# A change to a kernel

A Trainium2 kernel in Tile for eight cores. Each change is traced through the code before it is run; then its result is given, and at the end why.

## The inputs

From the reference program:

~~~python
D_MODEL = 2048
BATCH = 1
SEQ = 256
DEPTH = 1
N_MIXERS = 2
EXPAND = 2
BRANCH_WIDTH = EXPAND * D_MODEL
SC_WIDTH = 3
LRU_CONV_WIDTH = 4
LRU_HEAD_DIM = 256
LRU_HEADS = BRANCH_WIDTH // LRU_HEAD_DIM
RGLRU_C = 8.0
N_CONV_LAYERS = (DEPTH + 1) // N_MIXERS
N_LRU_LAYERS = DEPTH // N_MIXERS
EPS = 1e-6
kernel_name = "hybrid_shortconv_rglru_adaln"
_drawn_inputs = setup_float32
def setup_float32(seed: int = 0) -> dict:
    key = jax.random.key(0)
    ks = jax.random.split(key, 24)
    D, E, H, Dh = D_MODEL, BRANCH_WIDTH, LRU_HEADS, LRU_HEAD_DIM
    nA, nB = N_CONV_LAYERS, N_LRU_LAYERS
    f32 = jnp.float32
    n = lambda k, shape, s: jax.random.normal(k, shape, f32) * s
    x = jax.random.normal(ks[0], (BATCH, SEQ, D), f32)
    c = jax.random.normal(ks[1], (BATCH, D), f32)
    norm_g = 1.0 + n(ks[2], (DEPTH, D), 0.02)
    ada_w = n(ks[3], (DEPTH, D, 3 * D), 0.5 * D ** -0.5)
    ada_b = n(ks[4], (DEPTH, 3 * D), 0.02)
    sc_w_in = n(ks[5], (nA, D, 4 * E), D ** -0.5)
    sc_conv_w = n(ks[6], (nA, SC_WIDTH, E), SC_WIDTH ** -0.5)
    sc_w_out = n(ks[7], (nA, E, D), E ** -0.5)
    lru_w_in = n(ks[8], (nB, D, 2 * E), D ** -0.5)
    lru_conv_w = n(ks[9], (nB, LRU_CONV_WIDTH, E), LRU_CONV_WIDTH ** -0.5)
    lru_conv_b = n(ks[10], (nB, E), 0.02)
    lru_w_a = n(ks[11], (nB, H, Dh, Dh), Dh ** -0.5)
    lru_b_a = n(ks[12], (nB, H, Dh), 0.02)
    lru_w_x = n(ks[13], (nB, H, Dh, Dh), Dh ** -0.5)
    lru_b_x = n(ks[14], (nB, H, Dh), 0.02)
    a_pow_c = jax.random.uniform(ks[15], (nB, E), f32, minval=0.9, maxval=0.999)
    a0 = a_pow_c ** (1.0 / RGLRU_C)
    lru_lambda = jnp.log(a0) - jnp.log1p(-a0)
    lru_w_out = n(ks[16], (nB, E, D), E ** -0.5)
    final_g = 1.0 + n(ks[17], (D,), 0.02)
    return {
        "x": x, "c": c, "norm_g": norm_g, "ada_w": ada_w, "ada_b": ada_b,
        "sc_w_in": sc_w_in, "sc_conv_w": sc_conv_w, "sc_w_out": sc_w_out,
        "lru_w_in": lru_w_in, "lru_conv_w": lru_conv_w, "lru_conv_b": lru_conv_b,
        "lru_w_a": lru_w_a, "lru_b_a": lru_b_a, "lru_w_x": lru_w_x, "lru_b_x": lru_b_x,
        "lru_lambda": lru_lambda, "lru_w_out": lru_w_out, "final_g": final_g,
    }
def setup_float32(seed=0):
    import zlib
    import numpy as np
    out = dict(_drawn_inputs(seed))
    spreads = {}
    factors = {'norm_g': 5.944, 'ada_b': 2.767, 'final_g': 2.829}
    for name, (base, spread) in spreads.items():
        noise = np.random.default_rng([zlib.crc32(name.encode()), seed]).standard_normal(out[name].shape)
        drawn = base * np.exp(spread * noise) if base else spread * noise
        out[name] = __import__('jax').numpy.asarray(drawn.astype(out[name].dtype))
    for name, factor in factors.items():
        out[name] = (out[name] * factor).astype(out[name].dtype)
    return out
def setup_inputs():
    return {k: jnp.asarray(v).astype(jnp.bfloat16) for k, v in setup_float32(0).items()}
~~~

## The kernel

This version passes the check below.

~~~python
import ml_dtypes
import numpy as np
from concourse import bass, mybir
from concourse.libnrt import PhysicalAddress
from concourse.replica_groups import get_dma_mask_from_physical, logical_to_physical_core_id
BF = mybir.dt.bfloat16
F32 = mybir.dt.float32
ALU = mybir.AluOpType
AF = mybir.ActivationFunctionType
GROUPS = [list(range(8))]
D, S, E = 2048, 256, 4096
KT = D // 128
EPS = 1e-6
CHUNKS = [(0, 4), (4, 8), (8, 12), (12, 16)]
ADA_AFTER = [1, 5, 8]
IN_FLIGHT = 1100 << 10
ALL = ("core_a", "core_b", "hbm")
def input_shard_spec():
    return {
        "c": (None, ALL),
        "ada_w": (None, ALL, None),
        "sc_conv_w": (None, None, ALL),
    }
def kernel(tc, ins, outs):
    nc = tc.nc
    out = outs[0]
    V, A, P, T, SP = nc.vector, nc.scalar, nc.gpsimd, nc.tensor, nc.sync
    bf = lambda a: np.asarray(a, dtype=ml_dtypes.bfloat16)
    r = np.arange(32)
    sel2_d = nc.inline_tensor(bf(r[:, None] % 2 == np.arange(2)[None, :]), name="t_sel2")
    with (
        tc.sbuf_pool(name="sb", bufs=1) as sb,
        tc.psum_pool(name="ps", bufs=1) as ps,
        tc.manual_schedule(),
    ):
        def bank(i, shape, dtype=F32, name=None):
            return ps.tile(shape, dtype, name=name or f"bank{i}", tag=f"b{i}")
        c_rows = sb.tile([2, 128], BF, name="c_rows")
        par_rows = sb.tile([60, 128], BF, name="par_rows")
        ident = sb.tile([128, 128], BF, name="ident")
        identf = sb.tile([128, 128], F32, name="identf")
        onesf = sb.tile([128, 128], F32, name="onesf")
        sel2 = sb.tile([32, 2], BF, name="sel2")
        ones_r = sb.tile([16, 128], BF, name="ones_r")
        fg_row = sb.tile([1, D], BF, name="fg_row")
        zeros = sb.tile([128, 512], BF, name="zeros")
        x_in = [sb.tile([128, D], BF, name=f"x_in{t}", tag=f"x_in{t}") for t in range(2)]
        ada_t = [sb.tile([128, 2, 2, (k1 - k0) * 128], BF, name=f"ada{i}", tag=f"ada{i}") for i, (k0, k1) in enumerate(CHUNKS)]
        adag = sb.tile([128, 2, D], BF, name="adag")
        w_t = [[sb.tile([128, 4, 256], BF, name=f"w{h}_{k}") for k in range(KT)] for h in range(2)]
        cv_t = [sb.tile([128, S + 2], F32, name=f"cv{i}") for i in range(2)]
        modall = [sb.tile([32, (k1 - k0) * 128], BF, name=f"modall{i}") for i, (k0, k1) in enumerate(CHUNKS)]
        gall = sb.tile([16, D], BF, name="gall")
        gb_row = sb.tile([1, D], BF, name="gb_row")
        wo_t = [sb.tile([128, 8, 256], BF, name=f"wo{e}") for e in range(4)]
        yall = [sb.tile([128, 8, S], BF, name=f"yall{e}") for e in range(4)]
        ssall = [sb.tile([128, 9], F32, name=f"ssall{t}") for t in range(2)]
        every = [sb.tile([128, 8, 256], BF, name=f"every{t}") for t in range(2)]
        V.memset(zeros[:], 0.0)
        for t in range(2):
            V.memset(ssall[t][:, 8:9], EPS)
        V.memset(onesf[:], 1.0)
        V.memset(ones_r[:], 1.0)
        P.memset(ident[:], 1.0)
        P.affine_select(out=ident[:], in_=ident[:], compare_op=ALU.is_equal, fill=0.0, base=0,
                        pattern=[[-1, 128]], channel_multiplier=1)
        P.affine_select(out=identf[:], in_=onesf[:], compare_op=ALU.is_equal, fill=0.0, base=0,
                        pattern=[[-1, 128]], channel_multiplier=1)
        for i in range(2):
            P.memset(cv_t[i][:, 0:2], 0.0)
        queue = []
        def load(dst, src, limit=True):
            i = SP.dma_start(out=dst, in_=src)
            size = 2 * int(np.prod(dst.shape))
            queue.append((i, size))
            total = 0
            for j in range(len(queue) - 1, -1, -1):
                total += queue[j][1]
                if limit and total > IN_FLIGHT:
                    tc.add_manual_dep(i.ins, queue[j][0].ins.name,
                                      mybir.DependencyInfo(mybir.DependencyClass.Sync, mybir.DependencyReason.DATA),
                                      reason="few loads in flight")
                    break
            return i
        ada = ins["ada_w"][0].rearrange("d (s f) -> d s f", s=3)
        wout = ins["sc_w_out"][0].rearrange("(r e p) d -> p e r d", r=8, e=4)
        win = ins["sc_w_in"][0].rearrange("(k p) (g e) -> p k g e", p=128, g=4)
        def load_ada(i, limit=True):
            k0, k1 = CHUNKS[i]
            for kk in range(2):
                load(ada_t[i][:, kk], ada[kk * 128:(kk + 1) * 128, 0:2, k0 * 128:k1 * 128], limit)
        def load_x(t, c0, c1):
            load(x_in[t][:, c0:c1], ins["x"][0, t * 128:(t + 1) * 128, c0:c1], False)
        A.dma_start(out=c_rows[:], in_=ins["c"][0].rearrange("(k p) -> k p", p=128))
        A.dma_start(out=par_rows[28:60], in_=ins["ada_b"][0, 0:2 * D].rearrange("(k p) -> k p", p=128))
        A.preload_act_table(AF.Silu)
        load_x(0, 0, 1024)
        load_ada(0, False)
        load_x(0, 1024, 2048)
        load_x(1, 0, 1024)
        load_x(1, 1024, 1536)
        load_x(1, 1536, 2048)
        P.dma_start(out=par_rows[0:16], in_=ins["norm_g"][0].rearrange("(k p) -> k p", p=128))
        P.dma_start(out=par_rows[16:28], in_=ins["sc_conv_w"][0].rearrange("t (j p) -> (t j) p", p=128))
        P.dma_start(out=sel2[:], in_=sel2_d[:])
        load(gb_row[:], ins["ada_b"][0:1, 2 * D:3 * D], False)
        load(fg_row[:], ins["final_g"][:].unsqueeze(0), False)
        pid = SP.partition_id()
        def load_w(h, k):
            return load(w_t[h][k][:], win[:, k, :, bass.ds(pid * 512 + h * 256, 256)])
        with tc.collective(
            replica_groups=GROUPS,
            shared_outs=[t[:] for t in (*modall, gall, *yall, *ssall, *every)],
            sems=16,
        ) as cc:
            slots = iter(cc.sems)
            pe_pid = T.partition_id()
            def exchange(dst, src, **how):
                sem = next(slots)
                inc = cc.remote_dma_broadcast_einops(dst, src, remote_sem=sem, **how)
                cc.wait_inc(sem, inc, acquire=[dst])
            warm = bank(0, [128, 512], name="warm")
            def keep_warm(n):
                for _ in range(n):
                    T.matmul(warm[:], lhsT=zeros[:, 0:128], rhs=zeros[:], start=True, stop=True)
            keep_warm(3)
            cT = bank(6, [128, 2], name="cT")
            T.matmul(cT[:], lhsT=c_rows[:], rhs=ident[0:2, 0:2], start=True, stop=True)
            sc = sb.tile([128, 2, 32], BF, name="sc")
            A.activation(out=sc[:], in_=cT[:].unsqueeze(2).to_broadcast([128, 2, 32]), func=AF.Silu)
            A.preload_act_table(AF.Sqrt)
            Gc = sb.tile([128, KT], F32, name="Gc")
            SHc = sb.tile([128, KT], F32, name="SHc")
            parT = sb.tile([128, 60], F32, name="parT")
            ab1 = sb.tile([128, 16], F32, name="ab1")
            def mod_rows(i):
                k0, k1 = CHUNKS[i]
                n = (k1 - k0) * 128
                row = sb.tile([128, n], BF, name=f"modrow{i}", tag="modrow", bufs=2)
                parts = 1 if i else 2
                m = n // parts
                for part in range(parts):
                    pr = bank(6 + part, [128, m], name=f"mrow{i}_{part}")
                    for kk in range(2):
                        for s in range(2):
                            j = kk * 2 + s
                            mm = T.matmul(pr[32 * j:32 * j + 32, :], lhsT=sc[:, kk, :], rhs=ada_t[i][:, kk, s, part * m:(part + 1) * m],
                                          start=True, stop=True)
                    if part:
                        V.tensor_copy(out=row[:, part * m:(part + 1) * m], in_=pr[:])
                    else:
                        A.activation(out=row[:, 0:m], in_=pr[:], func=AF.Copy)
                exchange(modall[i][:], row[0::32, :], repeat="R p f -> S (R p) f")
                return mm
            def load_weights(after):
                w = 0
                for i, before in enumerate(ADA_AFTER + [KT], 1):
                    while w < before:
                        dma = load_w(0, w)
                        if w == 0:
                            tc.add_manual_dep(dma.ins, after.ins.name,
                                              mybir.DependencyInfo(mybir.DependencyClass.Sync, mybir.DependencyReason.DATA),
                                              reason="behind the first exchange")
                        w += 1
                    if i < len(CHUNKS):
                        load_ada(i)
                for k in range(4):
                    load_w(1, k)
                for kk in range(2):
                    for c0 in (0, 1024):
                        load(adag[:, kk, c0:c0 + 1024], ada[kk * 128:(kk + 1) * 128, 2, c0:c0 + 1024])
                for k in range(4, KT):
                    load_w(1, k)
                for e in (3, 0, 1, 2):
                    for rr in (0, 4):
                        load(wo_t[e][:, rr:rr + 4], wout[:, e, rr:rr + 4, bass.ds(pid * 256, 256)])
            mt = {}
            def mod_cols(i, coefs=True):
                k0, k1 = CHUNKS[i]
                mt[i] = bank(7, [128, k1 - k0, 2], name=f"mt{i}")
                for j in range(k1 - k0):
                    T.matmul(mt[i][:, j, :], lhsT=modall[i][:, j * 128:(j + 1) * 128], rhs=sel2[:], start=True, stop=True)
                if coefs:
                    mod_coefs(i)
            def mod_coefs(i):
                k0, k1 = CHUNKS[i]
                V.tensor_tensor(out=Gc[:, k0:k1], in0=mt[i][:, :, 1], in1=ab1[:, k0:k1], op=ALU.add)
                V.tensor_tensor(out=SHc[:, k0:k1], in0=mt[i][:, :, 0], in1=parT[:, 28 + k0:28 + k1], op=ALU.add)
                V.tensor_tensor(out=Gc[:, k0:k1], in0=Gc[:, k0:k1], in1=parT[:, k0:k1], op=ALU.mult)
            ss = sb.tile([128, 2, 9], F32, name="ss")
            V.memset(ss[:], 0.0)
            V.memset(ss[:, :, 8:9], EPS)
            junk = [sb.tile([128, 1024], BF, name=f"junk{i}") for i in range(2)]
            ms = sb.tile([128, 2], F32, name="ms")
            rstd = sb.tile([128, 2], F32, name="rstd")
            xT = [sb.tile([128, 4, S], BF, name=f"xT{i}", tag=f"xT{i}") for i in range(4)]
            px = [bank(2 + i, [128, 4, S], BF, name=f"px{i}") for i in range(4)]
            pieces = {0: 0, 1: 0}
            def squares(eng, t, c0, c1):
                i = pieces[t]
                pieces[t] = i + 1
                x, acc = x_in[t][:, c0:c1], ss[:, t, i:i + 1]
                if eng is A:
                    A.activation(out=junk[0][:, 0:c1 - c0], in_=x, func=AF.Square, scale=D ** -0.5, accum_out=acc)
                else:
                    V.scalar_tensor_tensor(out=junk[1][:, 0:c1 - c0], in0=x, scalar=1.0 / D, in1=x, op0=ALU.mult, op1=ALU.mult, accum_out=acc)
            def cols(t):
                return slice(t * 128, (t + 1) * 128)
            def turn(t, hh):
                for k in range(8 * hh, 8 * hh + 8):
                    T.transpose(px[k // 4][:, k % 4, cols(t)], x_in[t][:, k * 128:(k + 1) * 128], ident[:])
            def take(eng, t, kg):
                if eng is A:
                    A.activation(out=xT[kg][:, :, cols(t)], in_=px[kg][:, :, cols(t)], func=AF.Copy)
                else:
                    V.tensor_copy(out=xT[kg][:, :, cols(t)], in_=px[kg][:, :, cols(t)])
            Rs = sb.tile([128, S], F32, name="Rs")
            def row_scale(t):
                V.tensor_reduce(out=ms[:, t:t + 1], in_=ss[:, t], axis=mybir.AxisListType.X, op=ALU.add)
                V.reciprocal(out=ms[:, t:t + 1], in_=ms[:, t:t + 1])
                A.activation(out=rstd[:, t:t + 1], in_=ms[:, t:t + 1], func=AF.Sqrt)
                T.matmul(R[:, cols(t)], lhsT=rstd[:, t:t + 1].to_broadcast([128, 128]), rhs=identf[:], start=True, stop=True)
            hT = [sb.tile([128, S], BF, name=f"h{k}") for k in range(KT)]
            def norm(kg, j0, j1, scale, c=slice(0, S)):
                V.tensor_tensor(out=xT[kg][:, j0:j1, c], in0=xT[kg][:, j0:j1, c],
                                in1=scale.unsqueeze(1).to_broadcast([128, j1 - j0, c.stop - c.start]), op=ALU.mult)
            def make_h(k, eng=None, c=slice(0, S)):
                src = xT[k // 4][:, k % 4, c]
                if (eng or (A if k % 2 else V)) is V:
                    V.tensor_scalar(out=hT[k][:, c], in0=src, scalar1=Gc[:, k:k + 1], scalar2=SHc[:, k:k + 1], op0=ALU.mult, op1=ALU.add)
                else:
                    A.activation(out=hT[k][:, c], in_=src, func=AF.Identity, scale=Gc[:, k:k + 1], bias=SHc[:, k:k + 1])
            rows = sb.tile([128, 2, 256], F32, name="rows")
            own = bass.ds(pe_pid * 256, 256)
            squares(V, 0, 0, 1024)
            turn(0, 0)
            take(V, 0, 0)
            take(V, 0, 1)
            load_weights(mod_rows(0))
            R = bank(6, [128, S], name="R")
            squares(V, 0, 1024, 1536)
            squares(A, 0, 1536, 2048)
            keep_warm(1)
            turn(0, 1)
            parT_p = bank(7, [128, 60], name="parT_p")
            T.matmul(parT_p[:], lhsT=par_rows[:], rhs=ident[0:60, 0:60], start=True, stop=True)
            V.tensor_copy(out=parT[:], in_=parT_p[:])
            cw_c = parT[:, 16:28]
            V.tensor_scalar(out=ab1[:], in0=parT[:, 44:60], scalar1=1.0, scalar2=None, op0=ALU.add)
            turn(1, 0)
            squares(A, 1, 0, 512)
            row_scale(0)
            squares(V, 1, 512, 1024)
            turn(1, 1)
            mod_cols(0, False)
            squares(V, 1, 1024, 1280)
            squares(A, 1, 1280, 1536)
            squares(V, 1, 1536, 1728)
            squares(A, 1, 1728, 2048)
            keep_warm(1)
            row_scale(1)
            norm(0, 0, 1, R[:, cols(0)], cols(0))
            mod_coefs(0)
            make_h(0, V, cols(0))
            take(A, 1, 0)
            A.activation(out=Rs[:], in_=R[:], func=AF.Copy)
            take(A, 1, 1)
            GB = {0: (0, 0), 3: (0, 1), 1: (1, 0), 2: (1, 1)}
            def proj(acc, h, k, e, first, last, c=slice(0, S)):
                for g in (3, 0, 2, 1):
                    b, half = GB[g]
                    T.matmul(acc[2 * e + b][:, half, c], lhsT=w_t[h][k][:, g, e * 128:(e + 1) * 128], rhs=hT[k][:, c],
                             start=first and c.start == 0 and g in (3, 2), stop=last, skip_group_check=True)
            norm(0, 0, 1, R[:, cols(1)], cols(1))
            make_h(0, V, cols(1))
            accA = [bank(i, [128, 2, S], name=f"accA{i}") for i in range(4)]
            proj(accA, 0, 0, 0, True, False, cols(0))
            norm(0, 1, 2, Rs[:])
            make_h(1, V)
            mod_rows(1)
            for e, t in ((1, 0), (0, 1), (1, 1)):
                proj(accA, 0, 0, e, True, False, cols(t))
            pb = bank(7, [128, 2, 256], name="pb")
            for i, row in enumerate((gb_row, fg_row)):
                T.matmul(pb[:, i, :], lhsT=ones_r[0:1], rhs=row[:, own], start=i == 0, stop=i == 1, skip_group_check=True)
            A.activation(out=rows[:], in_=pb[:], func=AF.Copy)
            norm(0, 2, 4, Rs[:])
            make_h(2)
            make_h(3)
            for kg in (2, 3):
                for t in range(2):
                    take(V, t, kg)
            norm(1, 0, 4, Rs[:])
            yT = [sb.tile([128, S], BF, name=f"y{e}") for e in range(4)]
            def gating(acc, e, j):
                pq, pr = acc[2 * e], acc[2 * e + 1]
                cv = cv_t[j % 2]
                vv = sb.tile([128, S], F32, name=f"vv{j}", tag="vv", bufs=2)
                sg = sb.tile([128, S], F32, name=f"sg{j}", tag="sg", bufs=2)
                u = sb.tile([128, S], F32, name=f"u{j}", tag="u", bufs=2)
                tt = sb.tile([128, S], F32, name=f"tt{j}", tag="tt", bufs=2)
                A.activation(out=vv[:], in_=pr[:, 1, :], func=AF.Copy)
                V.tensor_tensor(out=cv[:, 2:], in0=pr[:, 0, :], in1=vv[:], op=ALU.mult)
                A.activation(out=sg[:], in_=pq[:, 1, :], func=AF.Silu)
                yield
                A.activation(out=u[:], in_=cv[:, 2:], func=AF.Copy, scale=cw_c[:, 8 + j:9 + j])
                V.tensor_tensor(out=tt[:], in0=pq[:, 0, :], in1=sg[:], op=ALU.mult)
                V.scalar_tensor_tensor(out=u[:], in0=cv[:, 1:S + 1], scalar=cw_c[:, 4 + j:5 + j], in1=u[:], op0=ALU.mult, op1=ALU.add)
                V.scalar_tensor_tensor(out=u[:], in0=cv[:, 0:S], scalar=cw_c[:, j:j + 1], in1=u[:], op0=ALU.mult, op1=ALU.add)
                yield
                V.tensor_tensor(out=yT[j][:], in0=u[:], in1=tt[:], op=ALU.mult)
                exchange(yall[j][:], yT[j][:], repeat="R p s -> S p R s")
            rows_at = {3: 2, 7: 3}
            cols_at = {2: 1, 6: 2, 10: 3}
            hs_at = {2: (4, 5, 6, 7), 6: (8, 9, 10, 11), 10: (12, 13, 14, 15)}
            for k in range(KT):
                for e in (1, 0) if k else ():
                    proj(accA, 0, k, e, False, k == KT - 1)
                if k in cols_at:
                    mod_cols(cols_at[k])
                    for kh in hs_at[k]:
                        make_h(kh)
                if k in rows_at:
                    mod_rows(rows_at[k])
                if k == 3:
                    norm(2, 0, 4, Rs[:])
                if k == 5:
                    norm(3, 0, 4, Rs[:])
                    A.preload_act_table(AF.Silu)
            for j in range(2):
                for _ in gating(accA, j, j):
                    pass
            v_pid = V.partition_id()
            accB = [bank(4 + i, [128, 2, S], name=f"accB{i}") for i in range(4)]
            grow = sb.tile([128, 1024], BF, name="grow")
            gate = sb.tile([128, 256], BF, name="gate")
            BOTH = 12
            for k in range(BOTH):
                for e in range(2):
                    proj(accB, 1, k, e, k == 0, False)
                if k == 5:
                    for h in range(2):
                        pr = bank(h, [128, 512], name=f"grow_p{h}")
                        for kk in range(2):
                            for b in range(2):
                                j = kk * 2 + b
                                T.matmul(pr[32 * j:32 * j + 32, :], lhsT=sc[:, kk, :], rhs=adag[:, kk, b * 1024 + h * 512:b * 1024 + h * 512 + 512], start=True, stop=True)
                        A.activation(out=grow[:, h * 512:h * 512 + 512], in_=pr[:], func=AF.Copy)
                    for b in range(2):
                        exchange(gall[0:16, b * 1024:(b + 1) * 1024], grow[32 * b::64], repeat="R p f -> S (R p) f")
                if k == 10:
                    pg = bank(2, [128, 256], name="pg")
                    T.matmul(pg[:], lhsT=ones_r[:], rhs=gall[:, own], start=True, stop=True)
                    V.tensor_tensor(out=gate[:], in0=pg[:], in1=rows[:, 0, :], op=ALU.add)
            for k in range(BOTH, KT):
                proj(accB, 1, k, 0, False, k == KT - 1)
            g2 = gating(accB, 0, 2)
            next(g2)
            next(g2)
            for k in range(BOTH, KT):
                proj(accB, 1, k, 1, False, k == KT - 1)
            g3 = gating(accB, 1, 3)
            next(g3)
            for g in (g2, g3):
                for _ in g:
                    pass
            A.preload_act_table(AF.Sqrt)
            for r in (0, 4):
                V.tensor_tensor(out=wo_t[3][:, r:r + 4], in0=wo_t[3][:, r:r + 4],
                                in1=gate[:].unsqueeze(1).to_broadcast([128, 4, 256]), op=ALU.mult)
            po = [bank(t, [128, 256], name=f"po{t}") for t in range(2)]
            pu = [bank(2 + t, [128, 256], name=f"pu{t}") for t in range(2)]
            def outp(e, t):
                for r in range(8):
                    first, last = (e == 0 and r == 0, e == 2 and r == 7) if e < 3 else (r == 0, False)
                    T.matmul((pu if e < 3 else po)[t][:], lhsT=yall[e][:, r, t * 128:(t + 1) * 128], rhs=wo_t[e][:, r, :],
                             start=first, stop=last)
            def join(t):
                tmp = sb.tile([128, 256], F32, name=f"tmp{t}", tag="tmp", bufs=1)
                res = sb.tile([128, 256], BF, name=f"res{t}")
                V.tensor_tensor(out=tmp[:], in0=pu[t][:], in1=gate[:], op=ALU.mult)
                V.tensor_tensor(out=res[:], in0=tmp[:], in1=x_in[t][:, bass.ds(v_pid * 256, 256)], op=ALU.add)
                return res
            def finish(t, res):
                outp(3, t)
                T.matmul(po[t][:], lhsT=ident[:], rhs=res[:], start=False, stop=True)
            zg = [sb.tile([128, 256], BF, name=f"zg{t}") for t in range(2)]
            st = [sb.tile([128, 4], F32, name=f"st{t}") for t in range(2)]
            fin = [sb.tile([128, 8, 256], BF, name=f"fin{t}") for t in range(2)]
            def scaled(t):
                zz = sb.tile([128, 256], BF, name=f"zz{t}", tag="zz", bufs=1)
                V.tensor_tensor(out=zg[t][:], in0=po[t][:], in1=rows[:, 1, :], op=ALU.mult)
                A.activation(out=zz[:], in_=po[t][:], func=AF.Square, scale=D ** -0.5, accum_out=st[t][:, 0:1])
            def sums(t):
                exchange(ssall[t][:, 0:8], st[t][:, 0:1], repeat="R p f -> S p (R f)")
            def rms(t):
                V.tensor_reduce(out=st[t][:, 1:2], in_=ssall[t][:], axis=mybir.AxisListType.X, op=ALU.add)
                V.reciprocal(out=st[t][:, 2:3], in_=st[t][:, 1:2])
                A.activation(out=st[t][:, 3:4], in_=st[t][:, 2:3], func=AF.Sqrt)
            def to_rank0(t, arrived):
                for arm in tc.SwitchCoreId([mybir.EngineType.Pool]):
                    rank, phys, masks = chip(arm)
                    to = PhysicalAddress.from_phys(phys[0], node_id=arm.node_id_4)
                    if rank:
                        cc.remote_dma(every[t][:, rank, :], zg[t][:], remote_sem=arrived, pid=to.pnc, local_sem=sent[t],
                                      routing_id=to.rid, dma_engine_mask=masks[rank])
            def chip(arm):
                rank = arm.logical % 8
                phys = [logical_to_physical_core_id(arm.logical - rank + r, arm.node_id_4) for r in range(8)]
                return rank, phys, [get_dma_mask_from_physical(p, phys[0]) for p in phys]
            def store(t, arrived):
                dest = out[0, t * 128:(t + 1) * 128, :].rearrange("p (r n) -> p r n", r=8)
                for arm in tc.SwitchCoreId([mybir.EngineType.Pool, mybir.EngineType.SP, mybir.EngineType.DVE,
                                            mybir.EngineType.Activation]):
                    rank, phys, masks = chip(arm)
                    if rank:
                        cc.wait_inc(sent[t], bin(masks[rank]).count("1"), acquire_for_writing=[zg[t][:]], block_collective=True)
                    else:
                        cc.wait_inc(arrived, sum(bin(m).count("1") for m in masks[1:]), acquire=[every[t][:]])
                        for r0, r1 in ((0, 1), (1, 3), (3, 6)):
                            V.tensor_scalar(out=fin[t][:, r0:r1, :], in0=every[t][:, r0:r1, :] if r0 else zg[t][:].unsqueeze(1),
                                            scalar1=st[t][:, 3:4], scalar2=None, op0=ALU.mult)
                        A.activation(out=fin[t][:, 6:8, :], in_=every[t][:, 6:8, :], func=AF.Copy, scale=st[t][:, 3:4])
                        for r0, r1 in ((0, 3), (3, 6), (6, 8)):
                            SP.dma_start(out=dest[:, r0:r1, :], in_=fin[t][:, r0:r1, :])
            arrived = [next(slots) for t in range(2)]
            sent = [next(slots) for t in range(2)]
            for e in range(3):
                for t in range(2):
                    outp(e, t)
            res = [join(t) for t in range(2)]
            for t in range(2):
                finish(t, res[t])
                scaled(t)
                to_rank0(t, arrived[t])
                if t:
                    rms(0)
                sums(t)
            store(0, arrived[0])
            rms(1)
            store(1, arrived[1])
~~~

## The check

Each version is built for the chip and then run in the instruction-level simulator with its race detector on. The run must end, and the outputs must be finite and agree with the reference within bounds. A version can fail by a data race, a semaphore race, a deadlock, NaN or inf, wrong values, a read of memory that it has not written, or a refusal by the build. The simulator fills memory that was never written with NaN and refuses most reads of bytes that still belong to an earlier tile. Tile gives a tile its slot at its first write; tiles of one tag take their slots in the order in which the code first writes them, while other ready work may be reordered; a deadlock over slots is found when the kernel is built.

## Change 1, to the kernel above

~~~diff
--- before.py
+++ after.py
@@ -115,10 +115,11 @@
         ) as cc:
             slots = iter(cc.sems)
             pe_pid = T.partition_id()
-            def exchange(dst, src, **how):
+            def exchange(dst, src, later=False, **how):
                 sem = next(slots)
                 inc = cc.remote_dma_broadcast_einops(dst, src, remote_sem=sem, **how)
-                cc.wait_inc(sem, inc, acquire=[dst])
+                wait = lambda: cc.wait_inc(sem, inc, acquire=[dst])
+                return wait if later else wait()
             warm = bank(0, [128, 512], name="warm")
             def keep_warm(n):
                 for _ in range(n):
@@ -146,12 +147,13 @@
                             j = kk * 2 + s
                             mm = T.matmul(pr[32 * j:32 * j + 32, :], lhsT=sc[:, kk, :], rhs=ada_t[i][:, kk, s, part * m:(part + 1) * m],
                                           start=True, stop=True)
+                    first = mm if part == 0 else first
                     if part:
                         V.tensor_copy(out=row[:, part * m:(part + 1) * m], in_=pr[:])
                     else:
                         A.activation(out=row[:, 0:m], in_=pr[:], func=AF.Copy)
                 exchange(modall[i][:], row[0::32, :], repeat="R p f -> S (R p) f")
-                return mm
+                return first
             def load_weights(after):
                 w = 0
                 for i, before in enumerate(ADA_AFTER + [KT], 1):
@@ -240,6 +242,7 @@
             R = bank(6, [128, S], name="R")
             squares(V, 0, 1024, 1536)
             squares(A, 0, 1536, 2048)
+            squares(V, 1, 512, 1024)
             keep_warm(1)
             turn(0, 1)
             parT_p = bank(7, [128, 60], name="parT_p")
@@ -249,17 +252,16 @@
             V.tensor_scalar(out=ab1[:], in0=parT[:, 44:60], scalar1=1.0, scalar2=None, op0=ALU.add)
             turn(1, 0)
             squares(A, 1, 0, 512)
+            squares(A, 1, 1024, 1280)
             row_scale(0)
-            squares(V, 1, 512, 1024)
             turn(1, 1)
             mod_cols(0, False)
-            squares(V, 1, 1024, 1280)
-            squares(A, 1, 1280, 1536)
-            squares(V, 1, 1536, 1728)
-            squares(A, 1, 1728, 2048)
+            squares(V, 1, 1280, 1536)
+            squares(V, 1, 1536, 1792)
+            squares(A, 1, 1792, 2048)
             keep_warm(1)
+            norm(0, 0, 1, R[:, cols(0)], cols(0))
             row_scale(1)
-            norm(0, 0, 1, R[:, cols(0)], cols(0))
             mod_coefs(0)
             make_h(0, V, cols(0))
             take(A, 1, 0)
@@ -277,6 +279,7 @@
             proj(accA, 0, 0, 0, True, False, cols(0))
             norm(0, 1, 2, Rs[:])
             make_h(1, V)
+            keep_warm(1)
             mod_rows(1)
             for e, t in ((1, 0), (0, 1), (1, 1)):
                 proj(accA, 0, 0, e, True, False, cols(t))
@@ -392,7 +395,7 @@
                 V.tensor_tensor(out=zg[t][:], in0=po[t][:], in1=rows[:, 1, :], op=ALU.mult)
                 A.activation(out=zz[:], in_=po[t][:], func=AF.Square, scale=D ** -0.5, accum_out=st[t][:, 0:1])
             def sums(t):
-                exchange(ssall[t][:, 0:8], st[t][:, 0:1], repeat="R p f -> S p (R f)")
+                return exchange(ssall[t][:, 0:8], st[t][:, 0:1], later=True, repeat="R p f -> S p (R f)")
             def rms(t):
                 V.tensor_reduce(out=st[t][:, 1:2], in_=ssall[t][:], axis=mybir.AxisListType.X, op=ALU.add)
                 V.reciprocal(out=st[t][:, 2:3], in_=st[t][:, 1:2])
@@ -408,21 +411,24 @@
                 rank = arm.logical % 8
                 phys = [logical_to_physical_core_id(arm.logical - rank + r, arm.node_id_4) for r in range(8)]
                 return rank, phys, [get_dma_mask_from_physical(p, phys[0]) for p in phys]
-            def store(t, arrived):
+            def scale(t, r0, r1):
                 dest = out[0, t * 128:(t + 1) * 128, :].rearrange("p (r n) -> p r n", r=8)
+                for q0, q1 in ((0, 1), (1, r1)) if r0 == 0 else ((r0, r1),):
+                    src = every[t][:, q0:q1, :] if q0 else zg[t][:].unsqueeze(1)
+                    if q0 < 6:
+                        V.tensor_scalar(out=fin[t][:, q0:q1, :], in0=src, scalar1=st[t][:, 3:4], scalar2=None, op0=ALU.mult)
+                    else:
+                        A.activation(out=fin[t][:, q0:q1, :], in_=src, func=AF.Copy, scale=st[t][:, 3:4])
+                SP.dma_start(out=dest[:, r0:r1, :], in_=fin[t][:, r0:r1, :])
+            def rank0_arms():
                 for arm in tc.SwitchCoreId([mybir.EngineType.Pool, mybir.EngineType.SP, mybir.EngineType.DVE,
                                             mybir.EngineType.Activation]):
-                    rank, phys, masks = chip(arm)
-                    if rank:
-                        cc.wait_inc(sent[t], bin(masks[rank]).count("1"), acquire_for_writing=[zg[t][:]], block_collective=True)
-                    else:
-                        cc.wait_inc(arrived, sum(bin(m).count("1") for m in masks[1:]), acquire=[every[t][:]])
-                        for r0, r1 in ((0, 1), (1, 3), (3, 6)):
-                            V.tensor_scalar(out=fin[t][:, r0:r1, :], in0=every[t][:, r0:r1, :] if r0 else zg[t][:].unsqueeze(1),
-                                            scalar1=st[t][:, 3:4], scalar2=None, op0=ALU.mult)
-                        A.activation(out=fin[t][:, 6:8, :], in_=every[t][:, 6:8, :], func=AF.Copy, scale=st[t][:, 3:4])
-                        for r0, r1 in ((0, 3), (3, 6), (6, 8)):
-                            SP.dma_start(out=dest[:, r0:r1, :], in_=fin[t][:, r0:r1, :])
+                    yield chip(arm)
+            def wait_columns(t, rank, masks):
+                if rank:
+                    cc.wait_inc(sent[t], bin(masks[rank]).count("1"), acquire_for_writing=[zg[t][:]], block_collective=True)
+                else:
+                    cc.wait_inc(arrived[t], sum(bin(m).count("1") for m in masks[1:]), acquire=[every[t][:]])
             arrived = [next(slots) for t in range(2)]
             sent = [next(slots) for t in range(2)]
             for e in range(3):
@@ -435,7 +441,20 @@
                 to_rank0(t, arrived[t])
                 if t:
                     rms(0)
-                sums(t)
-            store(0, arrived[0])
+                got = sums(t)
+                if t == 0:
+                    got()
+            for rank, phys, masks in rank0_arms():
+                wait_columns(0, rank, masks)
+                if rank == 0:
+                    scale(0, 0, 3)
+                    scale(0, 6, 8)
+            got()
             rms(1)
-            store(1, arrived[1])
+            for rank, phys, masks in rank0_arms():
+                if rank == 0:
+                    scale(0, 3, 6)
+                wait_columns(1, rank, masks)
+                if rank == 0:
+                    for r0, r1 in ((0, 3), (3, 6), (6, 8)):
+                        scale(1, r0, r1)
~~~

### Trace

1. Hunks in order.
 - `exchange` gains `later` and returns either the closure `wait` or `wait()`. This touches the semaphore slots.
 - `mod_rows` returns `first`, the last part-0 matmul, instead of `mm`. This moves the manual dependency of the first `load_w`.
 - `squares(V, 1, 512, 1024)` moves up ahead of a `keep_warm(1)`.
 - `squares(A, 1, 1024, 1280)` moves up, the tail pieces are recut, and `norm(0, 0, 1, R[:, cols(0)], cols(0))` moves ahead of `row_scale(1)`. This touches `ss`, `junk` and bank 6.
 - A new `keep_warm(1)` stands after `proj(accA, 0, 0, 0, True, False, cols(0))`. This touches tag b0.
 - `sums` passes `later=True`. `store` is split into `scale`, `rank0_arms` and `wait_columns`, and the final loop is rebuilt. This touches `fin`, `every`, `zg`, `arrived`, `sent`.

2. `exchange`. Does the closure capture the right semaphore? `sem`, `inc` and `dst` are locals of each call, so each lambda keeps its own. The slots used are modall 4, gall 2, yall 4, ssall 2, arrived 2, sent 2, which is 16 of `sems=16`. With `later=False` the wait is issued at once, as before.

3. `mod_rows`. Is `first` bound before it is read? At part 0, `first = mm if part == 0 else first` takes `mm`; at part 1 of chunk 0 it takes the old `first`. Only `load_weights(mod_rows(0))` uses the return value. The weight loads into `w_t[0][0]` now start after the part-0 matmul. They write buffers that nothing has touched, so the earlier start harms no data.

4. Squares of t=1. `pieces[1]` now runs: i=0 V 512–1024, i=1 A 0–512, i=2 A 1024–1280, i=3 V 1280–1536, i=4 V 1536–1792, i=5 A 1792–2048. The union is 0–2048 with no overlap, and columns 0..5 stay below the EPS column 8. `row_scale(1)` comes after all six. `junk[0]` is written only by A and `junk[1]` only by V, with widths at most 512 of 1024. The moved V piece needs only `load_x(1, 0, 1024)`, which hangs on no compute.

5. The moved `norm`. It reads `R[:, cols(0)]` (bank 6), which `row_scale(0)` writes, and `xT[0][:, 0:1, 0:128]`, which `take(V, 0, 0)` writes; both precede it. Next, `row_scale(1)` has the PE write `R[:, cols(1)]` in the same bank. Tile orders that matmul behind the V read. On V the reduce and reciprocal of t=1 follow the norm, then A's square root, then the PE: no cycle. Its `start=True` clears bits and not data, as the Trainium skill's PSUM page says, so `R[:, cols(0)]` survives for `A.activation(out=Rs[:], in_=R[:], func=AF.Copy)`.

6. The new `keep_warm(1)`. Its body is `T.matmul(warm[:], lhsT=zeros[:, 0:128], rhs=zeros[:], start=True, stop=True)`, where `warm = bank(0, [128, 512], name="warm")`. `bank` gives tag `b0`, in a pool with `bufs=1`, so tag b0 has a single slot.
 Trips of `keep_warm` in code order: three matmuls before `cT`; one before `turn(0, 1)`; one before the moved `norm`; then the new one.
 Between the third call and the new one stand `accA = [bank(i, [128, 2, S], name=f"accA{i}") for i in range(4)]` and `proj(accA, 0, 0, 0, True, False, cols(0))`. `accA[0]` has tag b0 too. The proj call has e=0; its first trip is g=3, `GB[3] = (0, 1)`, so it writes `acc[0][:, 1, 0:128]`, which is `accA[0]`. That is the first write of `accA[0]`, where it must receive the b0 slot.

7. Who holds the slot then? `warm` took it at its first write, in `keep_warm(3)`. A tile gives its slot back by a release that depends on all of its accessors. The accessors of `warm` now include the matmul of the new `keep_warm(1)`, which stands after the first write of `accA[0]`.
 So the matmul into `accA[0]` needs the release of `warm`, and that release needs the later matmul into `warm`. Under `tc.manual_schedule()` both are on the PE in the order written. The later one cannot go before the `proj` matmul, and that one cannot start before the later one. This is a cycle.

8. Could something break the cycle? A fresh `warm` would, but `warm` is created once, outside the function, and `keep_warm` closes over that tile. A second slot would, but `bufs=1`. Lifting the warm matmul ahead of the `proj` would, but manual scheduling keeps the PE's order, and nothing in the code asks for that move. Before the change the last `keep_warm` stood before `accA`'s first write, so the release of `warm` came in time.
 Could bank 0 simply be overwritten instead? With `start=True` that matmul would also destroy the partial sums of `accA[0]`, but slot allocation is met first.

9. The tail, briefly. `got()` at t=0 waits before `rms(0)` in trip t=1. The t=1 closure is called before `rms(1)`. In the first set of arms rank 0 waits for `arrived[0]`, then `scale(0, 0, 3)` splits into (0,1) from `zg[0]` and (1,3) from `every[0]`, and `scale(0, 6, 8)` goes to A. The second set does (3,6), waits for `arrived[1]`, and then stores (0,3), (3,6), (6,8) of t=1. All eight blocks of both row tiles are covered. Other ranks wait for `sent[0]` and `sent[1]` in the two sets. `scale` reads `st[t][:, 3:4]` after the matching `rms(t)`. No fault shows there.

10. Weighing. The recut squares, the moved norm, the deferred wait and the split store close. The `keep_warm(1)` placed after the first write into `accA[0]` does not: `warm` and `accA[0]` share the only slot of b0, and the use of the old tile follows the first write of the new one on the same in-order engine. It does not depend on timing, and it would be met while the kernel is built. The forecast is a deadlock over the slot of tag b0; a refusal of a stale tile is the less likely shape of the same fault.

Verdict before the run: it deadlocks (chance of passing: 3 in 100).

### Result

The version deadlocked.

~~~text
concourse.bass_interp.DeadlockException: Deadlock detected!
Tile accA0_386 (needed by I-390, InstMatmult from kernel.py::274) is waiting for a slot of tag 'b0' of pool 'ps' (bufs=1); all of that tag's slots are held by warm_202.
If the tiles on a line above must be live at the same time, raise bufs= for their tag or give some of them another tag.
Core 0, ins I-391, InstMatmult from kernel.py::274 deadlocked waiting for instruction I-390, InstMatmult from kernel.py::274 to start in instruction I-391
Core 0, ins I-392, InstMatmult from kernel.py::274 deadlocked waiting for instruction I-391, InstMatmult from kernel.py::274 to start in instruction I-392
Core 0, ins I-396, InstMatmult from kernel.py::126 deadlocked waiting for instruction I-393, InstMatmult from kernel.py::274 to start in instruction I-396
Core 0, ins I-399, InstMatmult from kernel.py::148 deadlocked waiting for instruction I-396, InstMatmult from kernel.py::126 to start in instruction I-399
Core 0, ins I-400, InstMatmult from kernel.py::148 deadlocked waiting for instruction I-399, InstMatmult from kernel.py::148 to start in instruction I-400
Core 0, ins I-401, InstMatmult from kernel.py::148 deadlocked waiting for instruction I-399, InstMatmult from kernel.py::148 to start in instruction I-401
Core 0, ins I-402, InstMatmult from kernel.py::148 deadlocked waiting for instruction I-400, InstMatmult from kernels/tile_own_e
~~~

## Trying a fix

Steps 6 and 7 already found it: accA0_386, first written by the proj matmul I-390, waits for warm_202 in tag 'b0' (bufs=1), whose release needs the added keep_warm(1). I-391 and I-392 queue behind it; I-396 (kernel.py::126) is that added `keep_warm(1)`, which closes the cycle, and the later lines merely queue behind. The final line is cut.

~~~diff
--- before.py
+++ after.py
@@ -280,5 +280,5 @@
             norm(0, 1, 2, Rs[:])
             make_h(1, V)
-            keep_warm(1)
+            T.matmul(bank(6, [128, 512], name="warm6")[:], lhsT=zeros[:, 0:128], rhs=zeros[:], start=True, stop=True)
             mod_rows(1)
             for e, t in ((1, 0), (0, 1), (1, 1)):
~~~

The last use of warm now precedes the first write of accA0, so b0 is released. The warming matmul keeps its place and writes a fresh tile of 2 KiB, one bank, in tag b6. Both readers of the last range of R, the norm and the copy into Rs, stand earlier, and mrow1_0 is written later. The new risk is that handover in b6. The deadlock may also have hidden a fault in the rebuilt tail, though its counts and sixteen slots recount correctly. Chance of passing: 88 in 100.

The patched version passed the check.

The pass confirms that a fresh tile in tag `b6` removes the slot deadlock and that the rebuilt tail behind it meets the check; the patched version was not run on a chip. It cures the fault and gives up no part of the change: the warming matmul keeps its place, and `mrow1_0` now takes its slot after `warm6`. By the same rule a call of `keep_warm(1)` ahead of the first `proj` would remove the cycle too.

## Why change 1 failed

The rule comes from Tile: a slot is taken at a tile's first write, and the release of the old tile depends on every access to it. With one slot and a fixed order on the tensor queue, every use of `warm` has to stand before the first write of `accA[0]`. Before the change it did, since the last `keep_warm(1)` stood ahead of `row_scale(1)`, well before `proj`.

On a chip. The build stops while the instructions are being ordered, so no program exists and nothing reaches a chip.

The trace in hindsight. Steps 6 and 7 decided it: they hold, and the patched version passes once they no longer apply.

Step 8, "A fresh `warm` would", is false for a tile left in `b0`: it would wait for the release of `accA[0]`, which later `proj` matmuls and `gating` still use. The fresh tile needs another tag that is free at that point. The second slot of step 8 would break the cycle but has no room, because the tags `b0` to `b7` already take all eight banks.

Step 4, "needs only `load_x(1, 0, 1024)`", is too narrow: the piece also follows `V.memset(ss[:], 0.0)` and earlier Vector writes of `junk[1]`. All precede it on that engine, so nothing breaks. Step 1's "`squares(A, 1, 1024, 1280)` moves up" leaves out that this piece was `squares(V, 1, 1024, 1280)` before, so it also changes engine; step 4 counts it correctly under A.

Step 9, "`got()` at t=0 waits before `rms(0)`", is false: `cc.wait_inc` by default only declares a count, and the later read of `ssall[0]` in `rms(0)` waits. "rank 0 waits for `arrived[0]`" errs likewise, as do "waits for `arrived[1]`" and, in step 2, "the wait is issued at once": each call only declares a count, and the later accesses of the acquired buffer wait.

The doubt in step 10, a stale-tile refusal instead, is settled by the deadlock report.

To carry over. When a change adds a use of a tile made once and reached through a helper, such as `warm` in `keep_warm`, find the next tile of the same tag. With `bufs=1` and a manual schedule, check that the added use neither follows that tile's first write on the same engine nor waits for anything that does. Otherwise move it ahead of that write, or give it a fresh tile in a tag whose earlier tile has had its last use.
